# Full-width loading and splitting of the low-rank gate weights, whole score batches on the tensor engine, a reordered norm, and fewer warm-up matmuls

A Trainium2 kernel in raw Bass, reviewed for correctness before it was run.

## The reference

~~~python
import jax, jax.numpy as jnp
from jax import lax
import numpy as np
D_MODEL = 1024
BATCH = 1
SEQ = 256
DEPTH = 2
CONV_CH = 512
CONV_K = 3
GLA_HEADS = 4
GLA_DK = 64
GLA_DV = 128
GLA_KW = GLA_HEADS * GLA_DK
GLA_VW = GLA_HEADS * GLA_DV
GLA_RANK = 16
GLA_TAU = 16.0
GLA_CHUNK = 64
N_BRANCH = 2
IN_SIZES = (CONV_CH, CONV_CH, CONV_CH, GLA_KW, GLA_KW, GLA_VW, GLA_VW, GLA_RANK, D_MODEL, D_MODEL)
IN_COLS = 3 * CONV_CH + 2 * GLA_KW + 2 * GLA_VW + GLA_RANK + 2 * D_MODEL
D_FF = 2816
N_EXPERTS = 8
TOP_K = 2
D_FF_EXPERT = 3584
N_DENSE = (DEPTH + 1) // 2
N_MOE = DEPTH // 2
EPS = 1e-6
kernel_name = "hybrid_conv_gla_moe_block"
def rmsnorm(x, g):
    xf = x.astype(jnp.float32)
    y = xf * lax.rsqrt(jnp.mean(xf * xf, axis=-1, keepdims=True) + EPS)
    return (y * g.astype(jnp.float32)).astype(x.dtype)
def short_conv(u, w):
    c = u.shape[-1]
    return lax.conv_general_dilated(u, w.astype(u.dtype)[:, None, :], window_strides=(1,),
                                    padding=[(CONV_K - 1, 0)],
                                    dimension_numbers=("NWC", "WIO", "NWC"),
                                    feature_group_count=c)
def gla(q, k, v, log_a):
    bn, t, h, dk = q.shape
    dv = v.shape[-1]
    L = GLA_CHUNK
    n = t // L
    def to_chunks(z):
        return z.astype(jnp.float32).reshape(bn, n, L, h, z.shape[-1]).transpose(1, 0, 3, 2, 4)
    qc, kc, vc, gc = (to_chunks(z) for z in (q * (dk ** -0.5), k, v, log_a))
    causal = jnp.tril(jnp.ones((L, L), dtype=bool))
    def step(S, inp):
        q_, k_, v_, g_ = inp
        b = jnp.cumsum(g_, axis=-2)
        o_inter = jnp.einsum("bhlk,bhkv->bhlv", q_ * jnp.exp(b), S)
        diff = b[:, :, :, None, :] - b[:, :, None, :, :]
        decay = jnp.exp(jnp.where(causal[:, :, None], diff, -jnp.inf))
        scores = jnp.einsum("bhik,bhjk,bhijk->bhij", q_, k_, decay)
        o = o_inter + jnp.einsum("bhij,bhjv->bhiv", scores, v_)
        b_last = b[:, :, -1:, :]
        S = jnp.exp(b_last[:, :, 0, :])[..., None] * S + jnp.einsum(
            "bhjk,bhjv->bhkv", k_ * jnp.exp(b_last - b), v_)
        return S, o
    S0 = jnp.zeros((bn, h, dk, dv), jnp.float32)
    _, o = lax.scan(step, S0, (qc, kc, vc, gc))
    return o.transpose(1, 0, 3, 2, 4).reshape(bn, t, h, dv)
def token_mixer(hn, w_in, w_a2, b_a, conv_w, gla_norm_g, w_branch, w_out):
    bn, t, _ = hn.shape
    p = hn @ w_in
    idx, acc = [], 0
    for s in IN_SIZES[:-1]:
        acc += s
        idx.append(acc)
    xc, gb_c, gc_c, q, k, v, g_out, a_low, gate_a, gate_b = jnp.split(p, idx, axis=-1)
    y_a = gb_c * short_conv(gc_c * xc, conv_w)
    log_a = jax.nn.log_sigmoid((a_low @ w_a2 + b_a).astype(jnp.float32)) / GLA_TAU
    o = gla(q.reshape(bn, t, GLA_HEADS, GLA_DK), k.reshape(bn, t, GLA_HEADS, GLA_DK),
            v.reshape(bn, t, GLA_HEADS, GLA_DV), log_a.reshape(bn, t, GLA_HEADS, GLA_DK))
    o = rmsnorm(o, gla_norm_g).astype(hn.dtype).reshape(bn, t, GLA_VW)
    y_b = o * jax.nn.silu(g_out)
    ya_d = y_a @ w_branch[0]
    yb_d = y_b @ w_branch[1]
    merged = jax.nn.sigmoid(gate_a) * ya_d + jax.nn.sigmoid(gate_b) * yb_d
    return merged @ w_out
def swiglu(h, w_gate, w_up, w_down):
    return (jax.nn.silu(h @ w_gate) * (h @ w_up)) @ w_down
def moe(h, w_router, w_gate, w_up, w_down):
    logits = (h @ w_router).astype(jnp.float32)
    top_l, top_i = lax.top_k(logits, TOP_K)
    top_w = jax.nn.softmax(top_l, axis=-1)
    gates = jnp.sum(jax.nn.one_hot(top_i, N_EXPERTS, dtype=jnp.float32) * top_w[..., None],
                    axis=-2).astype(h.dtype)
    y = jnp.zeros_like(h)
    for e in range(N_EXPERTS):
        y = y + gates[..., e:e + 1] * swiglu(h, w_gate[e], w_up[e], w_down[e])
    return y
def setup_inputs(seed: int = 0) -> dict:
    key = jax.random.key(seed)
    ks = jax.random.split(key, 24)
    f32 = jnp.float32
    def nrm(k, shape, fan_in):
        return jax.random.normal(k, shape, f32) * (fan_in ** -0.5)
    def gain(k, shape):
        return 1.0 + 0.02 * jax.random.normal(k, shape, f32)
    return {
        "x": jax.random.normal(ks[0], (BATCH, SEQ, D_MODEL), f32),
        "ln1_g": gain(ks[1], (DEPTH, D_MODEL)),
        "w_in": nrm(ks[2], (DEPTH, D_MODEL, IN_COLS), D_MODEL),
        "w_a2": nrm(ks[3], (DEPTH, GLA_RANK, GLA_KW), GLA_RANK),
        "b_a": 0.1 * jax.random.normal(ks[4], (DEPTH, GLA_KW), f32),
        "conv_w": nrm(ks[5], (DEPTH, CONV_K, CONV_CH), CONV_K),
        "gla_norm_g": gain(ks[6], (DEPTH, GLA_DV)),
        "w_branch": nrm(ks[7], (DEPTH, N_BRANCH, CONV_CH, D_MODEL), CONV_CH),
        "w_out": nrm(ks[8], (DEPTH, D_MODEL, D_MODEL), D_MODEL),
        "ln2_g": gain(ks[9], (DEPTH, D_MODEL)),
        "ffn_w_gate": nrm(ks[10], (N_DENSE, D_MODEL, D_FF), D_MODEL),
        "ffn_w_up": nrm(ks[11], (N_DENSE, D_MODEL, D_FF), D_MODEL),
        "ffn_w_down": nrm(ks[12], (N_DENSE, D_FF, D_MODEL), D_FF),
        "w_router": nrm(ks[13], (N_MOE, D_MODEL, N_EXPERTS), D_MODEL),
        "moe_w_gate": nrm(ks[14], (N_MOE, N_EXPERTS, D_MODEL, D_FF_EXPERT), D_MODEL),
        "moe_w_up": nrm(ks[15], (N_MOE, N_EXPERTS, D_MODEL, D_FF_EXPERT), D_MODEL),
        "moe_w_down": nrm(ks[16], (N_MOE, N_EXPERTS, D_FF_EXPERT, D_MODEL), D_FF_EXPERT),
        "final_g": gain(ks[17], (D_MODEL,)),
    }
def reference(x, ln1_g, w_in, w_a2, b_a, conv_w, gla_norm_g, w_branch, w_out, ln2_g,
              ffn_w_gate, ffn_w_up, ffn_w_down, w_router, moe_w_gate, moe_w_up, moe_w_down,
              final_g):
    for l in range(DEPTH):
        x = x + token_mixer(rmsnorm(x, ln1_g[l]), w_in[l], w_a2[l], b_a[l], conv_w[l],
                            gla_norm_g[l], w_branch[l], w_out[l])
        h = rmsnorm(x, ln2_g[l])
        j = l // 2
        if l % 2 == 0:
            x = x + swiglu(h, ffn_w_gate[j], ffn_w_up[j], ffn_w_down[j])
        else:
            x = x + moe(h, w_router[j], moe_w_gate[j], moe_w_up[j], moe_w_down[j])
    return rmsnorm(x, final_g)
_drawn_inputs = setup_inputs
def setup_inputs(seed=0):
    import zlib
    import numpy as np
    out = dict(_drawn_inputs(seed))
    spreads = {}
    factors = {}
    for name, (base, spread) in spreads.items():
        noise = np.random.default_rng([zlib.crc32(name.encode()), seed]).standard_normal(out[name].shape)
        drawn = base * np.exp(spread * noise) if base else spread * noise
        out[name] = __import__('jax').numpy.asarray(drawn.astype(out[name].dtype))
    for name, factor in factors.items():
        out[name] = (out[name] * factor).astype(out[name].dtype)
    return out
~~~

## The kernel before

This version passed the check below.

Parts that the change does not touch are left out, as marked.

~~~python
from contextlib import ExitStack
import numpy as np
import concourse.bass as bass
from concourse import mybir
F32 = mybir.dt.float32
F32R = mybir.dt.float32r
I32 = mybir.dt.int32
ALU = mybir.AluOpType
ACT = mybir.ActivationFunctionType
AX = mybir.AxisListType
P = 128
D = 1024
SEQ = 256
TB = SEQ // P
KT = D // P
DEPTH = 2
CONV = 512
CB = CONV // P
TAPS = 3
HEADS = 4
DK = 64
DV = 128
KW = HEADS * DK
VW = HEADS * DV
HP = HEADS // 2
RANK = 16
TAU = 16.0
L = 64
NCH = SEQ // L
FF = 2816
NE = 8
TOPK = 2
FFE = 3584
EPS = 1e-6
LEVELS = [32, 16, 8, 4, 2, 1]
NL = len(LEVELS)
CHUNK = 2048
PIECE = CHUNK // 2
R = 6
R2 = 2 * R
H = 6
C_X, C_GB, C_GC = 0, CONV, 2 * CONV
C_Q = 3 * CONV
C_K = C_Q + KW
C_V = C_K + KW
C_GO = C_V + VW
C_AL = C_GO + VW
C_GA = C_AL + RANK
C_GBR = C_GA + D
WIN = ([("q", C_Q), ("k", C_K), ("v0", C_V), ("v1", C_V + 256), ("xc0", C_X), ("xc1", C_X + 256),
# ... lines 51 to 53 left out
MIX_CHUNKS = 1 + len(WIN) + 4 + 4
MIX_PIECES = 2 * MIX_CHUNKS
UNIT_NAMES = (["alow"] + [w[0] for w in WIN] + [f"ya{n}" for n in range(4)] + [f"yb{n}" for n in range(4)]
              + [f"wo{n}" for n in range(4)])
UNIT = {name: n for n, name in enumerate(UNIT_NAMES)}
UNIT_PIECES = {"alow": 2, **{w[0]: 4 + 2 * n for n, w in enumerate(WIN)}, "ya0": 44, "ya1": 44, "ya2": 46, "ya3": 46,
               "yb0": 48, "yb1": 48, "yb2": 50, "yb3": 50, "wo0": 56, "wo1": 56, "wo2": 58, "wo3": 58}
N_TURNED = 10
STEPS = FF // 256
FFN_PIECES = 6 * STEPS
ESTEPS = FFE // 512
ITEM_CHUNKS = 6 * ESTEPS
ITEM_PIECES = 2 * ITEM_CHUNKS
SLOTS = 128
EXTRA = (SEQ * TOPK) // (SLOTS + 1)
MAX_ITEMS = NE + EXTRA
MIX_BASE = [0, MIX_PIECES + FFN_PIECES]
FFN_BASE = MIX_PIECES
MOE_BASE = 2 * MIX_PIECES + FFN_PIECES
assert H == 6 and R == 6 and (ITEM_CHUNKS % R, ITEM_PIECES % H, ITEM_CHUNKS // R % 2) == (0, 0, 1)
K_ID, K_PW = 0, 128
K_BASE = K_PW + HEADS
K_TRI, K_ONE, K_IOTA, K_RESET = (K_BASE + P * n for n in range(4))
K_LVL = K_RESET + SEQ
K_REV = K_LVL + (NL + 1) * L
K_EID = K_REV + NE
K_END = K_EID + NE
# ... lines 81 to 96 left out
def trunk(nc, x_d, ln1_d, w_in_d, w_a2_d, small_d, gla_g_d, w_br_d, w_out_d, ln2_d, fg_d, fu_d, fd_d,
          w_r_d, eg_d, eu_d, ed_d, fin_d, const_d, out_d):
    with ExitStack() as ctx:
        def sb(name, shape, dt=F32):
            return ctx.enter_context(nc.sbuf_tensor(name, shape, dt))
        def sem(name):
            return ctx.enter_context(nc.semaphore(name))
        bank = [ctx.enter_context(nc.psum_tensor(f"bank{n}", [P, 512], F32)) for n in range(8)]
        WORK = 16904
        mem = sb("mem", [P, R * CHUNK + WORK])
        def raw(slot, first=0, size=CHUNK):
            if isinstance(slot, int):
                return mem[:, slot * CHUNK + first:slot * CHUNK + first + size]
# ... lines 110 to 131 left out
        wr_raw = sb("wr_raw", [P, KT, NE])
        def carve(at, *shape):
            n = int(np.prod(shape))
            flat = mem[:, R * CHUNK + at:R * CHUNK + at + n]
# ... lines 136 to 155 left out
        KEPT = WORK - 4096
# ... lines 157 to 213 left out
        stored = sem("stored")
        def later(ap, size):
            return ap.rearrange("p (n s m) -> p n s m", s=2, m=size)[:, :, 1, :]
        def unit_read(l, name):
# ... lines 218 to 220 left out
            if name[0] == "v":
                return v_done, 2 * l + int(name[1]) + 1
            if kind in ("xc", "gc", "gb", "go"):
                return {"xc": xc_done, "gc": gc_done, "gb": ya_made, "go": silu_done}[kind], 2 * l + n + 1
            if kind in ("ga", "gr"):
                return gate_done, 8 * l + 4 * (kind == "gr") + n + 1
            return {"ya": pa_done, "yb": pb_done}[kind], 4 * l + n + 1
        NORM_TURNED = [N_TURNED * (n // 2) + 6 * (n % 2) for n in range(4)]
        GATHER = (7, 0, 1, 7)
        def columns_used(q, *aps):
            if q not in [b + n for b in MIX_BASE for n in range(2)]:
                return aps
            return [ap.rearrange("p (k n) -> p k n", k=4)[:, :, 0:P] for ap in aps]
        def slot_of(c):
            return c % R + (R if c >= MOE_BASE // 2 else 0)
        def ring_half(n, i, r=0):
            return (i + r + (n // R + 1)) % 2
        block = ctx.enter_context(nc.Block())
        @block.sync
        def _(sp):
            def load(c, src, wait=None):
                if wait is not None:
                    sp.wait_ge(lo_done, wait)
                elif c >= R:
                    sp.wait_ge(lo_done, 2 * (c - R) + 2)
                dst = raw(c % R).rearrange("p (k n) -> p k n", k=src.shape[1])[:, :, 0:src.shape[2]]
                sp.dma_start(dst, src).then_inc(raw_in[c % R], 16)
            def rows(w, k0, nk, c0, ncol):
                return w[k0 * P:(k0 + nk) * P, c0:c0 + ncol].rearrange("(k p) n -> p k n", p=P)
            def load_gain(n, src):
                if n:
                    sp.wait_ge(hn_done, 4 * n)
                sp.dma_start(gain[:, :], src.partition_broadcast(P)).then_inc(gain_in, 16)
            for t in range(TB):
                sp.dma_start(x[:, t, :], x_d[0, t * P:(t + 1) * P, :]).then_inc(x_in[t], 16)
            sp.dma_start(const[:, 0:K_BASE], const_d[:, 0:K_BASE]).then_inc(base_in, 16)
            load_gain(0, ln1_d[0])
            load(0, rows(w_in_d[0], 0, KT, C_AL, P))
            load(1, rows(w_in_d[0], 0, KT, WIN[0][1], 256))
            sp.dma_start(small[:, :, :], small_d.rearrange("l p n -> p l n")).then_inc(mix_in, 16)
            sp.dma_start(wa2[:, :, :], w_a2_d.rearrange("l r n -> r l n")).then_inc(mix_in, 16)
            load(2, rows(w_in_d[0], 0, KT, WIN[1][1], 256))
            sp.dma_start(const[:, K_BASE:K_END], const_d[:, K_BASE:K_END]).then_inc(params_in, 16)
            sp.dma_start(glag[:, :, :], gla_g_d.partition_broadcast(P)).then_inc(params_in, 16)
            sp.dma_start(wr_raw[:, :, :], w_r_d[0].rearrange("(k p) e -> p k e", p=P)).then_inc(params_in, 16)
            for l in range(DEPTH):
                c = MIX_BASE[l] // 2
                if l:
                    load(c, rows(w_in_d[l], 0, KT, C_AL, P))
                c += 1
                for n, (_, col) in enumerate(WIN):
                    if l == 0 and n < 2:
                        continue
                    load(c + n, rows(w_in_d[l], 0, KT, col, 256))
                    if n == 12:
                        load_gain(2 * l + 1, ln2_d[l])
                c += len(WIN)
                for br in range(2):
# ... lines 279 to 284 left out
                if l == 0:
# ... lines 286 to 288 left out
                    with sp.Fori(0, (STEPS - 1) // 2) as r:
                        for s in range(2):
                            for n in range(3):
# ... lines 292 to 295 left out
                                else:
                                    w = w.rearrange("(m k p) n -> m p k n", p=P, k=2)[bass.ds(2 * r + s, 1)]
                                load(cc, w.rearrange("m p k n -> (m p) k n"), wait=12 * r + 2 * (cc - R) + 2)
                    load(c + 3 * STEPS - 1, rows(fd_d[0], 2 * (STEPS - 1), 2, 0, D))
                    load_gain(2, ln1_d[1])
            c = MOE_BASE // 2
            def load_slot(n, i, src, r=0):
                count = ITEM_CHUNKS * i + 6 * r + c + n
                sp.wait_ge(lo_done, 2 * (count - R2) + 2)
                sp.wait_ge(raw_in[(c + n) % R], 16 * (ITEM_CHUNKS // R * i + r + (c + n) // R))
                slot = ring_half(n, i, r) * R + (c + n) % R
                sp.dma_start(raw(slot).rearrange("p (k n) -> p k n", k=src.shape[1]), src
                             ).then_inc(raw_in[(c + n) % R], 16)
            def load_item(e, i):
                def gate_up(w, half, col):
                    w = w[0].rearrange("e (k p) n -> e p k n", p=P)[bass.ds(e, 1), :, 4 * half:4 * half + 4, col]
                    return w.rearrange("m p k n -> (m p) k n")
                def down(first):
                    w = ed_d[0].rearrange("e (k p) n -> e p k n", p=P)[bass.ds(e, 1), :, first]
                    return w.rearrange("m p k n -> (m p) k n")
# ... lines 316 to 340 left out
        def _(act):
# ... lines 342 to 347 left out
            def split(q, turn=None, used=None, slot=None):
                c = q // 2
                if q % 2 == 0:
                    act.wait_ge(raw_in[c % R], 16 * (c // R + 1) if turn is None else turn)
                if used is not None:
                    act.wait_ge(piece_used, used)
                elif q >= H:
                    act.wait_ge(piece_used, q - H + 1)
                src = raw(slot_of(c) if slot is None else slot, q % 2 * PIECE, PIECE)
                hi, src = columns_used(q, w_hi[:, q % H, :], src)
                nc.scalar.copy(hi, src).then_inc(hi_done, 1)
            def until(q):
                while cur[0] < q:
                    n = cur[0]
                    split(n)
                    cur[0] += 1
            def full(l, name):
                act.wait_ge(piece_used, MIX_BASE[l] + UNIT_PIECES[name])
                return bank[UNIT[name] % 4]
            def norm_squares(n, parts, done=0):
                for p in parts:
                    if n == 0:
# ... lines 370 to 375 left out
                    nc.scalar.activation(hn[:, p // 2, cols], x[:, p // 2, cols], ACT.Square,
                                         accum_out=ss[:, p:p + 1]).then_inc(sq_done, 1)
            def norm_transposed(n, parts):
                for m in parts:
                    act.wait_ge(turned, NORM_TURNED[n] + m + 1)
                    nc.scalar.copy(xt_hi[:, 2 * m:2 * m + 2, :],
                                   bank[4 * (n % 2) + m][:, :].rearrange("p (k t) -> p k t", k=2)).then_inc(th_done, 1)
            for l in range(DEPTH):
                base = MIX_BASE[l]
                def after(chunk, base=base):
                    until(base + 2 * chunk + 2 + H)
                if l == 0:
                    norm_squares(0, range(4))
                else:
                    norm_squares(2, range(4))
                norm_transposed(2 * l, (0, 1))
                until(base + 1)
                norm_transposed(2 * l, (2, 3))
                until(base + H)
                after(1)
                src = full(l, "q")
                nc.scalar.mul(qT[:, :, :], src[:, :].rearrange("p (b t) -> p b t", b=HP), DK ** -0.5).then_inc(q_done, 1)
                after(2)
                src = full(l, "k")
                nc.scalar.copy(kT[:, :, :], src[:, :].rearrange("p (b t) -> p b t", b=HP)).then_inc(k_done, 1)
                act.wait_ge(abs_done, l + 1)
                step(nc.scalar.activation(la[:, :, :], la[:, :, :], ACT.Exp, scale=-1.0))
# ... lines 403 to 420 left out
                act.wait_ge(ya_made, 2 * l + 2)
                nc.scalar.copy(ya_hi[:, :, :], cv[:, :, :]).then_inc(ya_h, 1)
                for n in range(2):
                    after(11 + n)
# ... lines 425 to 448 left out
                for n in range(2):
                    after(23 + n)
                    for m in range(2):
                        act.wait_ge(mg_made, 4 * l + 2 * n + m + 1)
                        kk = 4 * n + 2 * m
                        nc.scalar.copy(xt_hi[:, kk:kk + 2, :], gate[:, 1, kk:kk + 2, :]).then_inc(mg_h, 1)
                until(base + MIX_PIECES + H - 4)
                norm_squares(2 * l + 1, (0, 1))
# ... lines 457 to 460 left out
                if l == 0:
                    act.wait_ge(params_in, 48)
                    nc.scalar.copy(wr_hi[:, :, :], wr_raw[:, :, :]).then_inc(wr_h, 1)
                    q0 = FFN_BASE
                    until(q0 + 2 + H)
# ... lines 466 to 468 left out
                    act.wait_ge(hf_done, 1)
                    nc.scalar.copy(fh_hi[:, 0, :, :], hf[:, 0, :].rearrange("p (k t) -> p k t", k=2)).then_inc(fh_h, 1)
                    with act.Fori(0, (STEPS - 1) // 2) as r:
                        for s in range(2):
                            first = q0 + 4 + 6 * s
                            def loop_split(lo, hi, first=first):
                                for n in range(lo, hi):
                                    q = first + H + n
                                    split(q, turn=16 * r + 16 * (q // 2 // R + 1), used=12 * r + q - H + 1)
                            loop_split(0, 2)
                            act.wait_ge(piece_used, 12 * r + first + 2)
                            nc.scalar.activation(sg[:, :], bank[0][:, :], ACT.Silu).then_inc(sg_done, 1)
                            loop_split(2, 4)
# ... lines 482 to 486 left out
                    until(q0 + FFN_PIECES + H - 2)
            nc.scalar.copy(hn_hi[:, :, :], hn[:, :, :]).then_inc(hn_h, 1)
            act.wait_ge(dif_done, 1)
            nc.scalar.activation(rt[:, 64:66], rt[:, 66:68], ACT.Exp).then_inc(pex_done, 1)
# ... lines 491 to 495 left out
            def output_split(count):
                act.wait_ge(piece_used, count)
                for m in range(2):
                    nc.scalar.copy(ys_hi[:, 512 * m:512 * m + 512], bank[4 + m][:, :]).then_inc(ey_h, 1)
            gather_copies(1)
            act.wait_ge(routed, 1)
# ... lines 502 to 505 left out
            with act.Fori(0, n_items) as i:
                def item_split(lo, hi, r=None):
                    for n in range(lo, hi):
                        q = q0 + n
# ... lines 510 to 522 left out
                act.wait_ge(pt_full, i + 1)
                nc.scalar.copy(perm_t, bank[7][:, 0:SEQ]).then_inc(pt_done, 1)
                with act.Fori(0, ESTEPS - 1) as r:
                    item_split(10, 14, r)
                    act.wait_ge(t_full, ESTEPS * i + r + 1)
                    nc.scalar.copy(eh_hi[:, :, :], bank[6][:, :].rearrange("p (k s) -> p k s", k=4)).then_inc(eh_h, 1)
                    item_split(14, 16, r)
                    act.wait_ge(piece_used, ITEM_PIECES * i + 12 * r + q0 + 12)
                    nc.scalar.activation(sg[:, :], bank[0][:, :], ACT.Silu).then_inc(esg_done, 1)
                    item_split(16, 22, r)
                act.wait_ge(t_full, ESTEPS * i + ESTEPS)
                nc.scalar.copy(eh_hi[:, :, :], bank[6][:, :].rearrange("p (k s) -> p k s", k=4)).then_inc(eh_h, 1)
                item_split(ITEM_PIECES - 2, ITEM_PIECES)
                with act.If(n_items > i + 1):
# ... lines 537 to 540 left out
        def _(dve):
            cur = [0]
            chain = [0]
            def step(ins):
                chain[0] += 1
                ins.then_inc(dve_step, 1)
                dve.wait_ge(dve_step, chain[0])
            def split(q, done=None, slot=None):
                dve.wait_ge(hi_done, q + 1 if done is None else done)
                src = raw(slot_of(q // 2) if slot is None else slot, q % 2 * PIECE, PIECE)
                lo, src, hi = columns_used(q, w_lo[:, q % H, :], src, w_hi[:, q % H, :].bitcast(F32))
                nc.vector.tensor_tensor(lo, src, hi, ALU.subtract).then_inc(lo_done, 1)
            def until(q):
                while cur[0] < q:
                    n = cur[0]
                    split(n)
                    cur[0] += 1
            def full(l, name):
                dve.wait_ge(piece_used, MIX_BASE[l] + UNIT_PIECES[name])
                return bank[UNIT[name] % 4]
            def norm(n, add, between=None):
# ... lines 562 to 565 left out
                def mean_square(t):
                    dve.wait_ge(sq_half, 2 * n + t + 1)
                    dve.wait_ge(sq_done, 4 * n + 2 * t + 2)
                    nc.vector.scalar_tensor_tensor(out=ms[:, t:t + 1], in0=ss[:, 2 * t + 1:2 * t + 2], scalar=1.0 / D,
                                                   in1=ms[:, t:t + 1], op0=ALU.mult, op1=ALU.add).then_inc(ms_done, 1)
                def scaled(p):
                    t, cols = p // 2, slice(512 * (p % 2), 512 * (p % 2) + 512)
                    if p % 2 == 0:
                        dve.wait_ge(rs_done, 2 * n + t + 1)
                    if p == 0:
                        dve.wait_ge(gain_in, 16 * (n + 1))
                    nc.vector.scalar_tensor_tensor(out=hn[:, t, cols], in0=x[:, t, cols], scalar=rs[:, t:t + 1],
                                                   in1=gain[:, cols], op0=ALU.mult, op1=ALU.mult
                                                   ).then_inc(hn_done, 1)
                add(0)
                add(1)
                first_square(0)
                mean_square(0)
                if between is not None:
                    scaled(0)
                    between()
                add(2)
                add(3)
                first_square(1)
                scaled(0 if between is None else 1)
                mean_square(1)
                for p in range(1 if between is None else 2, 4):
                    scaled(p)
            def norm_transposed(n, parts):
                for m in parts:
                    dve.wait_ge(th_done, 4 * n + m + 1)
                    nc.vector.tensor_tensor(xt_lo[:, 2 * m:2 * m + 2, :],
                                            bank[4 * (n % 2) + m][:, :].rearrange("p (k t) -> p k t", k=2),
                                            xt_hi[:, 2 * m:2 * m + 2, :].bitcast(F32), ALU.subtract
                                            ).then_inc(tl_done, 1)
            def residual_add(p, src, n):
                t, cols = p // 2, slice(512 * (p % 2), 512 * (p % 2) + 512)
                nc.vector.tensor_tensor(x[:, t, cols], x[:, t, cols], src[:, :], ALU.add).then_inc(x_new, 1)
            nc.vector.memset(zeros[:, :].bitcast(F32), 0.0).then_inc(init_done, 1)
            nc.vector.memset(keys[:, :, :], 0.0)
            nc.vector.memset(gates[:, :, :], 0.0)
            step(nc.vector.memset(perm_t.bitcast(F32), 0.0))
            for l in range(DEPTH):
                base = MIX_BASE[l]
                taps = small[:, l, 0:CB * TAPS].rearrange("p (b j) -> p b j", b=CB)
                bias = small[:, l, CB * TAPS:CB * TAPS + HP]
                def after(chunk, base=base):
                    until(base + 2 * chunk + 2 + H)
                if l == 0:
                    norm(0, lambda p: None)
                else:
                    def add_ffn(p):
                        if p < 3:
                            dve.wait_ge(y_full, 1 + (1, 1, 2)[p])
                        else:
                            dve.wait_ge(piece_used, FFN_BASE + FFN_PIECES)
                        residual_add(p, bank[4 + p], 2)
                    norm(2, add_ffn)
                norm_transposed(2 * l, (0, 1))
                until(base + 1)
                norm_transposed(2 * l, (2, 3))
                until(base + H)
                src = full(l, "alow")
                nc.vector.tensor_copy(al[0:RANK, :], src[0:RANK, 0:SEQ]).then_inc(al_done, 1)
                after(0)
                after(1)
# ... lines 632 to 660 left out
                for j in range(TAPS):
# ... lines 662 to 668 left out
                    step(ins)
                def scores(batch):
                    h, first = batch // 2, 4 * (batch % 2)
                    if batch == 0:
                        step(nc.vector.memset(sc[:, :, :, :], 0.0))
                    dve.wait_ge(sc_full, 4 * l + batch + 1)
                    for m in range(first, min(first + 4, NL + 1)):
                        mask = const[:, K_LVL + m * L:K_LVL + (m + 1) * L].bitcast(I32)
# ... lines 677 to 742 left out
                for n in range(2):
                    dve.wait_ge(yt_h, 2 * l + n + 1)
                    nc.vector.tensor_tensor(yb_lo[:, 2 * n:2 * n + 2, :],
                                            bank[4 + n][:, :].rearrange("p (b t) -> p b t", b=2),
                                            yb_hi[:, 2 * n:2 * n + 2, :].bitcast(F32), ALU.subtract).then_inc(yt_l, 1)
                after(22)
                branch_a(1)
                for n in range(2):
# ... lines 751 to 765 left out
                    for m in range(2):
                        kk = 4 * n + 2 * m
                        dve.wait_ge(mg_h, 4 * l + 2 * n + m + 1)
                        nc.vector.tensor_tensor(xt_lo[:, kk:kk + 2, :], gate[:, 1, kk:kk + 2, :],
                                                xt_hi[:, kk:kk + 2, :].bitcast(F32), ALU.subtract).then_inc(mg_l, 1)
                until(base + MIX_PIECES + H - 4)
                def add_mixer(p, l=l):
                    t, half = p // 2, p % 2
                    if t == 0:
                        dve.wait_ge(y_full, 3 * l + 1)
                    else:
                        dve.wait_ge(piece_used, MIX_BASE[l] + MIX_PIECES - 2 + 2 * half)
                    residual_add(p, bank[UNIT[f"wo{2 * half + t}"] % 4], 2 * l + 1)
                norm(2 * l + 1, add_mixer, lambda: until(MIX_BASE[l] + MIX_PIECES + H - 3))
                norm_transposed(2 * l + 1, (0, 1))
                until(base + MIX_PIECES + H - 2)
                norm_transposed(2 * l + 1, (2, 3))
                if l == 0:
                    until(base + MIX_PIECES + H)
                    def hidden(count, s, used):
                        dve.wait_ge(sg_done, count)
                        dve.wait_ge(piece_used, used)
                        nc.vector.tensor_tensor(hf[:, s, :], sg[:, :], bank[1][:, :], ALU.mult).then_inc(hf_done, 1)
                        dve.wait_ge(fh_h, count)
                        nc.vector.tensor_tensor(fh_lo[:, s, :, :], hf[:, s, :].rearrange("p (k t) -> p k t", k=2),
                                                fh_hi[:, s, :, :].bitcast(F32), ALU.subtract).then_inc(fh_l, 1)
                    dve.wait_ge(wr_h, 1)
                    nc.vector.tensor_tensor(wr_lo[:, :, :], wr_raw[:, :, :], wr_hi[:, :, :].bitcast(F32), ALU.subtract
# ... lines 794 to 834 left out
            pick(lg, m2, one2)
            nc.vector.tensor_tensor(dif, m2, m1, ALU.subtract).then_inc(dif_done, 1)
            nc.vector.tensor_tensor(mask, one1, one2, ALU.add).then_inc(mask_done, 1)
            dve.wait_ge(rank_full, 1)
# ... lines 839 to 874 left out
            def output_split(count):
                for m in range(2):
                    dve.wait_ge(ey_h, count + m + 1)
                    nc.vector.tensor_tensor(ys_lo[:, 512 * m:512 * m + 512], bank[4 + m][:, :],
                                            ys_hi[:, 512 * m:512 * m + 512].bitcast(F32), ALU.subtract).then_inc(ey_l, 1)
            def residual(n, count, i):
                t, half = n // 2, n % 2
# ... lines 882 to 902 left out
            with dve.Fori(0, n_items) as i:
                def item_split(lo, hi, r=None):
                    for n in range(lo, hi):
                        done = ITEM_PIECES * i + q0 + n + 1
# ... lines 907 to 923 left out
                def hidden_lo(count):
                    dve.wait_ge(eh_h, count)
                    nc.vector.tensor_tensor(eh_lo[:, :, :], bank[6][:, :].rearrange("p (k s) -> p k s", k=4),
                                            eh_hi[:, :, :].bitcast(F32), ALU.subtract).then_inc(eh_l, 1)
                hidden(ESTEPS * i + 1, ITEM_PIECES * i + q0 + 8)
                dve.wait_ge(pt_full, i + 1)
# ... lines 930 to 943 left out
        def _(pool):
# ... lines 945 to 955 left out
            for l in range(DEPTH):
                root(2 * l)
                for h in range(HP):
# ... lines 959 to 971 left out
                    if h == 0:
                        pool.wait_ge(q_done, l + 1)
                        pool.wait_ge(k_done, l + 1)
                        if l:
                            pool.wait_ge(o_full, TB * l)
                    nc.gpsimd.tensor_tensor(kdT[:, h, :], kT[:, h, :], ex[:, NL, :], ALU.mult).then_inc(kd_made, 1)
                    if h == 0:
                        pool.wait_ge(eb_done, l + 1)
                        nc.gpsimd.tensor_tensor(qiT[:, :, :], qT[:, :, :], eb[:, :, :], ALU.mult).then_inc(qi_done, 1)
                    if h:
                        pool.wait_ge(sc_full, 4 * l + 2)
                    for n in range(NL):
                        nc.gpsimd.tensor_tensor(later(qe[:, n, :], LEVELS[n]), later(qT[:, h, :], LEVELS[n]),
# ... lines 985 to 1007 left out
        def _(pe):
            def mm(out, lhs, rhs, first=False, last=False):
                return nc.tensor.matmul(out, lhs, rhs, start=first, stop=last, skip_group_check=True)
            def mm3(out, sta, mov, first=False, last=False):
                mm(out, sta[0], mov[0], first)
                mm(out, sta[0], mov[1])
                return mm(out, sta[1], mov[0], False, last)
            def piece(q, done=None):
                pe.wait_ge(lo_done, q + 1 if done is None else done)
                return w_hi[:, q % H, :], w_lo[:, q % H, :]
            def pair(p, f):
# ... lines 1019 to 1051 left out
            def tokens(out, q0):
                for half in range(2):
# ... lines 1054 to 1056 left out
                        for t in range(TB):
                            ins = mm3(out[:, t * 256:(t + 1) * 256],
                                      (xt_hi[:, kk, t * P:(t + 1) * P], xt_lo[:, kk, t * P:(t + 1) * P]),
                                      pair(w, lambda a: a[:, k, :]), kk == 0 and t == 0, kk == KT - 1 and t == TB - 1)
                    ins.then_inc(piece_used, 1)
            def keep_warm(count):
                for _ in range(count):
                    mm(bank[7][:, :], zeros[:, :], zeros[:, 0:1].to_broadcast([P, 512]), True, True)
            pe.wait_ge(init_done, 1)
            keep_warm(19)
            pe.wait_ge(base_in, 16)
            for l in range(DEPTH):
                base = MIX_BASE[l]
                norm_transposed(2 * l)
                if l == 0:
                    keep_warm(8)
                out = claim(l, "alow")
                channels(out, base, 1, ready=8 * l)
                def win(n, base=base, l=l):
                    name = WIN[n][0]
                    out = claim(l, name)
                    f = tokens if name[:2] in ("v0", "v1", "go") else channels
                    f(out, base + 2 + 2 * n)
                win(0)
                pe.wait_ge(al_done, l + 1)
                if l == 0:
                    pe.wait_ge(mix_in, 32)
                else:
                    pe.wait_ge(sc_done, 4 * l)
                for h in range(HP):
                    ins = nc.tensor.matmul(bank[4][:, h * SEQ:(h + 1) * SEQ], wa2[:, l, h * P:(h + 1) * P],
                                           al[0:RANK, :], start=True, stop=True)
                ins.then_inc(z_full, 1)
                for n in range(1, 10):
                    win(n)
                def scores(batch, parts=(0, 1)):
                    h, first = batch // 2, 4 * (batch % 2)
                    if batch == 0:
                        pe.wait_ge(z_read, l + 1)
                    if 4 * l + batch:
                        pe.wait_ge(sc_done, 4 * l + batch)
                    pe.wait_ge(qk_done, HP * l + h + 1)
                    for m in range(first + 2 * parts[0], min(first + 2 * parts[-1] + 2, NL + 1)):
                        for c in range(NCH):
                            for a in range(2):
                                rows = slice(a * DK, (a + 1) * DK)
                                cols = slice(c * L, (c + 1) * L)
                                if m < NL:
                                    lhs, rhs, width = ke[rows, m, cols], later(qe[rows, m, cols], LEVELS[m]), L // 2
                                else:
                                    lhs, rhs, width = kT[rows, h, cols], qT[rows, h, cols], L
                                at = (m - first) * TB * L + c // 2 * width
                                ins = nc.tensor.matmul(bank[4 + a][(c % 2) * L:(c % 2 + 1) * L, at:at + width], lhs, rhs,
                                                       start=True, stop=True)
                    if parts[-1] == 1:
                        ins.then_inc(sc_full, 1)
                win(10)
                for n in (11, 12, 13):
                    win(n)
                    scores((n - 11) // 2, ((n - 11) % 2,))
                    if n == 12:
                        pe.wait_ge(kd_made, HP * l + HP)
                        pe.wait_ge(ya_l, l + 1)
                        if l:
                            pe.wait_ge(yb_done, TB * l)
                        for t in range(TB):
                            for h in range(HP):
                                at = (t * HP + h) * P
                                ins = nc.tensor.transpose(bank[7][:, at:at + P], kdT[:, h, t * P:(t + 1) * P], ident)
# ... lines 1126 to 1130 left out
                        for a in range(2):
                            rows = slice((c % 2) * L, (c % 2 + 1) * L)
                            head = 2 * h + a
                            at = (c // 2 * 2 + h) * DV
                            ins = nc.tensor.matmul(bank[6 + c % 2][a * DK:(a + 1) * DK, at:at + DV],
                                                   kd[rows, c // 2, h, a * DK:(a + 1) * DK],
                                                   v[rows, c // 2, head * DV:(head + 1) * DV], start=True, stop=True)
                ins.then_inc(inc_full, 1)
                win(14)
                scores(1, (1,))
                for n in (15, 16, 17, 18):
                    win(n)
                    if n in (16, 17):
                        scores(2, (n - 16,))
                    elif n == 18:
                        scores(3)
                win(19)
                pe.wait_ge(sc_done, 4 * (l + 1))
                pe.wait_ge(st_done, l + 1)
                pe.wait_ge(qi_done, l + 1)
                for t in range(TB):
                    for head in range(HEADS):
                        for c in range(2):
                            rows = slice(c * L, (c + 1) * L)
                            cols = slice(head * DV, (head + 1) * DV)
                            ins = mm(bank[6 + t][rows, cols], sc[rows, t, head, :], v[rows, t, cols], head == 0)
                ins.then_inc(o_part, 1)
                for a in range(2):
# ... lines 1159 to 1169 left out
                    if a == 0:
                        ins.then_inc(o_part, 1)
                def branch(q0, y, first, names, l=l):
                    outs = [claim(l, name) for name in names]
                    for half in range(2):
                        w = pair(piece(q0 + half), lambda a: a.rearrange("p (k n) -> p k n", k=2))
                        for k in range(2):
                            kk = 2 * half + k
                            if first is not None and k == 0:
                                pe.wait_ge(yt_l, first + half + 1)
                            for b in range(4):
                                ins = mm3(outs[b // 2][:, b % 2 * SEQ:(b % 2 + 1) * SEQ],
# ... lines 1182 to 1269 left out
                            if (t, half) in ((0, 1), (1, 0)):
                                ins.then_inc(y_full, 1)
            pe.wait_ge(wr_l, 1)
            for k in range(KT):
                if k % 2 == 0:
                    pe.wait_ge(tl_done, 12 + k // 2 + 1)
                ins = mm3(bank[0][0:NE, 0:SEQ], (wr_hi[:, k, :], wr_lo[:, k, :]), (xt_hi[:, k, :], xt_lo[:, k, :]),
                          k == 0, k == KT - 1)
            ins.then_inc(lg_full, 1)
            keep_warm(3)
            pe.wait_ge(lt_done, 1)
            for t in range(TB):
                ins = nc.tensor.transpose(bank[1][:, t * NE:(t + 1) * NE], lt[:, t * P:(t + 1) * P], ident[0:NE, 0:NE])
            ins.then_inc(lg_full, 1)
            keep_warm(12)
            pe.wait_ge(mask_done, 1)
            masks = rt[:, 80:96].rearrange("p (b e) -> p b e", b=TB)
            tri = const[:, K_TRI:K_TRI + P]
            nc.tensor.matmul(bank[5][:, 0:NE], tri, masks[:, 0, :], start=True, stop=True)
            nc.tensor.matmul(bank[5][:, NE:2 * NE], tri, masks[:, 1, :], start=True, stop=False)
            nc.tensor.matmul(bank[5][:, NE:2 * NE], ones, masks[:, 0, :], start=False, stop=True)
            nc.tensor.matmul(bank[5][:, 2 * NE:3 * NE], ones, masks[:, 0, :], start=True, stop=False)
            nc.tensor.matmul(bank[5][:, 2 * NE:3 * NE], ones, masks[:, 1, :], start=False, stop=True
                             ).then_inc(rank_full, 1)
            keep_warm(4)
            def gather(m, src):
                for d in range(4):
                    dd = 4 * (m % 2) + d
                    for t in range(TB):
                        ins = mm(bank[GATHER[m]][:, d * SLOTS:(d + 1) * SLOTS], src[:, t, dd * P:(dd + 1) * P],
                                 perm[:, t, :], d == 0 and t == 0, d == 3 and t == TB - 1)
                ins.then_inc(gather_full, 1)
            def clear_output():
                for m in range(2):
                    ins = mm(bank[4 + m][:, :], zeros[:, :], zeros[:, 0:1].to_broadcast([P, 512]), True)
                return ins
            def scatter(first, i, lo_count, gathered=True):
                for n in (first, first + 1):
                    t, half = n // 2, n % 2
# ... lines 1309 to 1395 left out
def kernel(**inputs):
# ... lines 1397 to 1408 left out
    args = [nc.dram_tensor(name, value.shape, F32, kind="ExternalInput").ap() for name, value in arrays.items()]
    args.append(nc.dram_tensor("out_0_dram", (1, SEQ, D), F32, kind="ExternalOutput").ap())
# ... lines 1411 to 1414 left out
~~~

## The change

The change simplifies the two-layer block. The a_low weight chunk is loaded and split at its full 256 columns like every other chunk, so the special case for its two pieces disappears. Each batch of GLA score matmuls is issued in one go after windows 11, 13, 16 and 18, rather than in halves spread between windows. In the norm that follows the mixer, the first scaled part is written after the second token block's residual adds. Several runs of warm-up matmuls are shortened or dropped.

~~~diff
--- before.py
+++ after.py
@@ -226,12 +226,8 @@
                 return gate_done, 8 * l + 4 * (kind == "gr") + n + 1
             return {"ya": pa_done, "yb": pb_done}[kind], 4 * l + n + 1
         NORM_TURNED = [N_TURNED * (n // 2) + 6 * (n % 2) for n in range(4)]
         GATHER = (7, 0, 1, 7)
-        def columns_used(q, *aps):
-            if q not in [b + n for b in MIX_BASE for n in range(2)]:
-                return aps
-            return [ap.rearrange("p (k n) -> p k n", k=4)[:, :, 0:P] for ap in aps]
         def slot_of(c):
             return c % R + (R if c >= MOE_BASE // 2 else 0)
         def ring_half(n, i, r=0):
             return (i + r + (n // R + 1)) % 2
@@ -242,9 +238,9 @@
                 if wait is not None:
                     sp.wait_ge(lo_done, wait)
                 elif c >= R:
                     sp.wait_ge(lo_done, 2 * (c - R) + 2)
-                dst = raw(c % R).rearrange("p (k n) -> p k n", k=src.shape[1])[:, :, 0:src.shape[2]]
+                dst = raw(c % R).rearrange("p (k n) -> p k n", k=src.shape[1])
                 sp.dma_start(dst, src).then_inc(raw_in[c % R], 16)
             def rows(w, k0, nk, c0, ncol):
                 return w[k0 * P:(k0 + nk) * P, c0:c0 + ncol].rearrange("(k p) n -> p k n", p=P)
             def load_gain(n, src):
@@ -254,9 +250,9 @@
             for t in range(TB):
                 sp.dma_start(x[:, t, :], x_d[0, t * P:(t + 1) * P, :]).then_inc(x_in[t], 16)
             sp.dma_start(const[:, 0:K_BASE], const_d[:, 0:K_BASE]).then_inc(base_in, 16)
             load_gain(0, ln1_d[0])
-            load(0, rows(w_in_d[0], 0, KT, C_AL, P))
+            load(0, rows(w_in_d[0], 0, KT, C_AL, 256))
             load(1, rows(w_in_d[0], 0, KT, WIN[0][1], 256))
             sp.dma_start(small[:, :, :], small_d.rearrange("l p n -> p l n")).then_inc(mix_in, 16)
             sp.dma_start(wa2[:, :, :], w_a2_d.rearrange("l r n -> r l n")).then_inc(mix_in, 16)
             load(2, rows(w_in_d[0], 0, KT, WIN[1][1], 256))
@@ -265,9 +261,9 @@
             sp.dma_start(wr_raw[:, :, :], w_r_d[0].rearrange("(k p) e -> p k e", p=P)).then_inc(params_in, 16)
             for l in range(DEPTH):
                 c = MIX_BASE[l] // 2
                 if l:
-                    load(c, rows(w_in_d[l], 0, KT, C_AL, P))
+                    load(c, rows(w_in_d[l], 0, KT, C_AL, 256))
                 c += 1
                 for n, (_, col) in enumerate(WIN):
                     if l == 0 and n < 2:
                         continue
@@ -353,10 +349,9 @@
                     act.wait_ge(piece_used, used)
                 elif q >= H:
                     act.wait_ge(piece_used, q - H + 1)
                 src = raw(slot_of(c) if slot is None else slot, q % 2 * PIECE, PIECE)
-                hi, src = columns_used(q, w_hi[:, q % H, :], src)
-                nc.scalar.copy(hi, src).then_inc(hi_done, 1)
+                nc.scalar.copy(w_hi[:, q % H, :], src).then_inc(hi_done, 1)
             def until(q):
                 while cur[0] < q:
                     n = cur[0]
                     split(n)
@@ -383,12 +378,9 @@
             for l in range(DEPTH):
                 base = MIX_BASE[l]
                 def after(chunk, base=base):
                     until(base + 2 * chunk + 2 + H)
-                if l == 0:
-                    norm_squares(0, range(4))
-                else:
-                    norm_squares(2, range(4))
+                norm_squares(2 * l, range(4))
                 norm_transposed(2 * l, (0, 1))
                 until(base + 1)
                 norm_transposed(2 * l, (2, 3))
                 until(base + H)
@@ -547,10 +539,10 @@
                 dve.wait_ge(dve_step, chain[0])
             def split(q, done=None, slot=None):
                 dve.wait_ge(hi_done, q + 1 if done is None else done)
                 src = raw(slot_of(q // 2) if slot is None else slot, q % 2 * PIECE, PIECE)
-                lo, src, hi = columns_used(q, w_lo[:, q % H, :], src, w_hi[:, q % H, :].bitcast(F32))
-                nc.vector.tensor_tensor(lo, src, hi, ALU.subtract).then_inc(lo_done, 1)
+                nc.vector.tensor_tensor(w_lo[:, q % H, :], src, w_hi[:, q % H, :].bitcast(F32),
+                                        ALU.subtract).then_inc(lo_done, 1)
             def until(q):
                 while cur[0] < q:
                     n = cur[0]
                     split(n)
@@ -581,25 +573,24 @@
                 add(1)
                 first_square(0)
                 mean_square(0)
                 if between is not None:
-                    scaled(0)
                     between()
                 add(2)
                 add(3)
                 first_square(1)
-                scaled(0 if between is None else 1)
+                scaled(0)
                 mean_square(1)
-                for p in range(1 if between is None else 2, 4):
+                for p in range(1, 4):
                     scaled(p)
             def norm_transposed(n, parts):
                 for m in parts:
                     dve.wait_ge(th_done, 4 * n + m + 1)
                     nc.vector.tensor_tensor(xt_lo[:, 2 * m:2 * m + 2, :],
                                             bank[4 * (n % 2) + m][:, :].rearrange("p (k t) -> p k t", k=2),
                                             xt_hi[:, 2 * m:2 * m + 2, :].bitcast(F32), ALU.subtract
                                             ).then_inc(tl_done, 1)
-            def residual_add(p, src, n):
+            def residual_add(p, src):
                 t, cols = p // 2, slice(512 * (p % 2), 512 * (p % 2) + 512)
                 nc.vector.tensor_tensor(x[:, t, cols], x[:, t, cols], src[:, :], ALU.add).then_inc(x_new, 1)
             nc.vector.memset(zeros[:, :].bitcast(F32), 0.0).then_inc(init_done, 1)
             nc.vector.memset(keys[:, :, :], 0.0)
@@ -618,9 +609,9 @@
                         if p < 3:
                             dve.wait_ge(y_full, 1 + (1, 1, 2)[p])
                         else:
                             dve.wait_ge(piece_used, FFN_BASE + FFN_PIECES)
-                        residual_add(p, bank[4 + p], 2)
+                        residual_add(p, bank[4 + p])
                     norm(2, add_ffn)
                 norm_transposed(2 * l, (0, 1))
                 until(base + 1)
                 norm_transposed(2 * l, (2, 3))
@@ -774,9 +765,9 @@
                     if t == 0:
                         dve.wait_ge(y_full, 3 * l + 1)
                     else:
                         dve.wait_ge(piece_used, MIX_BASE[l] + MIX_PIECES - 2 + 2 * half)
-                    residual_add(p, bank[UNIT[f"wo{2 * half + t}"] % 4], 2 * l + 1)
+                    residual_add(p, bank[UNIT[f"wo{2 * half + t}"] % 4])
                 norm(2 * l + 1, add_mixer, lambda: until(MIX_BASE[l] + MIX_PIECES + H - 3))
                 norm_transposed(2 * l + 1, (0, 1))
                 until(base + MIX_PIECES + H - 2)
                 norm_transposed(2 * l + 1, (2, 3))
@@ -1062,15 +1053,13 @@
             def keep_warm(count):
                 for _ in range(count):
                     mm(bank[7][:, :], zeros[:, :], zeros[:, 0:1].to_broadcast([P, 512]), True, True)
             pe.wait_ge(init_done, 1)
-            keep_warm(19)
+            keep_warm(16)
             pe.wait_ge(base_in, 16)
             for l in range(DEPTH):
                 base = MIX_BASE[l]
                 norm_transposed(2 * l)
-                if l == 0:
-                    keep_warm(8)
                 out = claim(l, "alow")
                 channels(out, base, 1, ready=8 * l)
                 def win(n, base=base, l=l):
                     name = WIN[n][0]
@@ -1088,16 +1077,16 @@
                                            al[0:RANK, :], start=True, stop=True)
                 ins.then_inc(z_full, 1)
                 for n in range(1, 10):
                     win(n)
-                def scores(batch, parts=(0, 1)):
+                def scores(batch):
                     h, first = batch // 2, 4 * (batch % 2)
                     if batch == 0:
                         pe.wait_ge(z_read, l + 1)
                     if 4 * l + batch:
                         pe.wait_ge(sc_done, 4 * l + batch)
                     pe.wait_ge(qk_done, HP * l + h + 1)
-                    for m in range(first + 2 * parts[0], min(first + 2 * parts[-1] + 2, NL + 1)):
+                    for m in range(first, min(first + 4, NL + 1)):
                         for c in range(NCH):
                             for a in range(2):
                                 rows = slice(a * DK, (a + 1) * DK)
                                 cols = slice(c * L, (c + 1) * L)
@@ -1107,14 +1096,14 @@
                                     lhs, rhs, width = kT[rows, h, cols], qT[rows, h, cols], L
                                 at = (m - first) * TB * L + c // 2 * width
                                 ins = nc.tensor.matmul(bank[4 + a][(c % 2) * L:(c % 2 + 1) * L, at:at + width], lhs, rhs,
                                                        start=True, stop=True)
-                    if parts[-1] == 1:
-                        ins.then_inc(sc_full, 1)
+                    ins.then_inc(sc_full, 1)
                 win(10)
                 for n in (11, 12, 13):
                     win(n)
-                    scores((n - 11) // 2, ((n - 11) % 2,))
+                    if n != 12:
+                        scores((n - 11) // 2)
                     if n == 12:
                         pe.wait_ge(kd_made, HP * l + HP)
                         pe.wait_ge(ya_l, l + 1)
                         if l:
@@ -1136,15 +1125,12 @@
                                                    kd[rows, c // 2, h, a * DK:(a + 1) * DK],
                                                    v[rows, c // 2, head * DV:(head + 1) * DV], start=True, stop=True)
                 ins.then_inc(inc_full, 1)
                 win(14)
-                scores(1, (1,))
                 for n in (15, 16, 17, 18):
                     win(n)
-                    if n in (16, 17):
-                        scores(2, (n - 16,))
-                    elif n == 18:
-                        scores(3)
+                    if n % 2 == 0:
+                        scores(n // 2 - 6)
                 win(19)
                 pe.wait_ge(sc_done, 4 * (l + 1))
                 pe.wait_ge(st_done, l + 1)
                 pe.wait_ge(qi_done, l + 1)
@@ -1275,9 +1261,8 @@
                     pe.wait_ge(tl_done, 12 + k // 2 + 1)
                 ins = mm3(bank[0][0:NE, 0:SEQ], (wr_hi[:, k, :], wr_lo[:, k, :]), (xt_hi[:, k, :], xt_lo[:, k, :]),
                           k == 0, k == KT - 1)
             ins.then_inc(lg_full, 1)
-            keep_warm(3)
             pe.wait_ge(lt_done, 1)
             for t in range(TB):
                 ins = nc.tensor.transpose(bank[1][:, t * NE:(t + 1) * NE], lt[:, t * P:(t + 1) * P], ident[0:NE, 0:NE])
             ins.then_inc(lg_full, 1)
@@ -1290,9 +1275,8 @@
             nc.tensor.matmul(bank[5][:, NE:2 * NE], ones, masks[:, 0, :], start=False, stop=True)
             nc.tensor.matmul(bank[5][:, 2 * NE:3 * NE], ones, masks[:, 0, :], start=True, stop=False)
             nc.tensor.matmul(bank[5][:, 2 * NE:3 * NE], ones, masks[:, 1, :], start=False, stop=True
                              ).then_inc(rank_full, 1)
-            keep_warm(4)
             def gather(m, src):
                 for d in range(4):
                     dd = 4 * (m % 2) + d
                     for t in range(TB):
~~~

## The check

The check is the build for the chip, then a run in the instruction-level simulator with its race detector on. The run must end, and the outputs must be finite and agree with the reference within bounds. The ways it can end:

A. it passes
B. a data race: two accesses to the same memory (SBUF, PSUM or DRAM) that nothing orders, a PSUM bank conflict among them
C. a semaphore race: a wait that different increments can meet, or an increment or clear that is not ordered with a wait and can change what the wait sees
D. deadlock or hang: instructions wait on each other for ever, whether the build finds the cycle, the simulator stops, or the run times out
E. NaN or inf turns up in an output or on the way
F. wrong values: finite, but they differ from the reference by more than the check allows
G. a read of memory that was never written or still holds another tile's data, or an access out of bounds
H. the build refuses the kernel: no space, an operand or instruction that the hardware rules do not allow, or a check of the builder such as low-precision accumulation
I. the chip stops the program with an error

## The review, before the run

**Score batches (most moved code).**
- Before, the PE issued batch 0 after windows 11 and 12, batch 1 after 13 and 14, batch 2 after 16 and 17, and batch 3 after 18.
- Now `(n - 11) // 2` gives 0 at n=11 and 1 at n=13, and `n // 2 - 6` gives 2 at 16 and 3 at 18. Each batch runs once.
- `range(first, min(first + 4, NL + 1))` covers m = 0..3 for even batches and 4..6 for odd ones, the same levels as the two halves. `sc_full` rises four times per layer, as the vector engine's `4 * l + batch + 1` needs.
- The PE waits (`z_read`, `sc_done`, `qk_done`) stay at the same windows, because the old first halves already held them. Only matmuls and `sc_full` increments move, and only earlier, so no new wait cycle arises here.

An earlier signal could drop an ordering that a consumer relied on.
- Batch 0's signal no longer implies window 12. Batch 1's no longer implies the state matmuls or window 14.
- Pool's `pool.wait_ge(sc_full, 4 * l + 2)` protects `qe`/`ke` of head pair 0. Their last reads are m=4,5 of batch 1, before the signal; m=6 reads `kT`/`qT`.
- The kdT transposes at n=12 precede batch 1 in PE order, and `kd_made` for h=1 comes before Pool's wait. There is no cycle.
- Banks 4 and 5: z is guarded by `z_read`, and each later batch by `sc_done, 4 * l + batch`. Column offsets are unchanged.

**Norm order.**
- With `between`, the order is now add 0, add 1, first_square(0), mean_square(0), between, add 2, add 3, first_square(1), scaled(0), mean_square(1), scaled 1..3. Each part is still scaled once, so `hn_done` rises by four.
- `between` splits up to piece base+60. Its ACT split needs `piece_used` base+55, which comes from the output projection and not from `hn`.
- `add_mixer` for t=1 needs base+56 and base+58, also independent of `hn`. The PE's transposes simply see `hn_done` later.
- scaled(0) still waits for `rs_done` and `gain_in`. The first comes after the squares, so ACT's scratch write of `hn` and the residual write of `x` are ordered before it.
- For layer 1, piece base+60 is the third expert piece, so its load must not wait on `hn_done`. That load is among the lines left out. This is the least trusted place. Its visible waits are on `lo_done` and `raw_in`, and nothing suggests a need for scaled(0).

**a_low chunk.**
- `C_AL` is 3072, so the load reads columns 3072..3327 of 5136, in bounds. The source is [128, 8, 256] and fills the 2048-element slot exactly.
- Dropping the destination slice is right if every chunk holds 2048 elements. The visible loads are 8x256 or 2x1024.
- ACT and DVE handle all 1024 elements of a piece, all written by the DMA. `piece_used`, `hi_done` and `lo_done` guard them as for any piece. The row stride stays 256, so the matmul reads the same weights.

**Warm-up matmuls.**
- They write zeros to bank 7 and signal nothing. The first gather into bank 7 sets start at d=0, t=0. The Trainium skill's PSUM page says such a matmul clears the written-bits of the whole bank over the quadrants it writes, so no later result needs the zeros.
- a_low shares bank 0 with the layer-0 transposes. The `ready` argument to `channels` points to a wait on `tl_done`, so the warm-up run did not provide this order.

**Small edits.**
- `norm_squares(2 * l, range(4))` equals both old branches.
- `residual_add` loses an unused argument, and both visible callers are updated. A hidden three-argument call or a hidden use of `columns_used` would stop the build, but nothing visible suggests one.

**Numerics.** The same products and sums are formed; only the schedule changes.

Chances: A 0.87, B 0.04, C 0.01, D 0.04, E 0.005, F 0.01, G 0.01, H 0.015, I 0.00.

Forecast: A

## The result

The version passed the check.

## Which parts matter

Each of these was run through the same check:

- the change without its part at lines 230 to 258 (from `def columns_used(q, *aps):`) of the kernel before: read memory that it had not written, or went out of bounds ("RuntimeError: Attempt to read data for sbuf tensor mem (id: 6) accessed memory that's partially uninitialized")
- the change without its part at lines 1092 to 1112 (from `def scores(batch, parts=(0, 1)):`) of the kernel before: passed the check

## Why

**Full-width a_low chunk.** This is the part that the runs pin down. `raw` is a view of `mem`, and a piece is 1024 elements: four k-rows of 256 columns. ACT now copies the whole piece with `nc.scalar.copy(w_hi[:, q % H, :], src)`, so the load must fill all 256 columns. `load(0, rows(w_in_d[0], 0, KT, C_AL, 256))` does.

In the first leave-out run, layer 0 keeps the load of `P` columns and the sliced destination, while both splits stay full width. Columns 128..255 of each k-row in slot 0 are then still unwritten when chunk 0 is split. The run stopped with "accessed memory that's partially uninitialized" on `mem`. The first split of that chunk is piece 0, at `until(base + 1)` with base 0. The message does not name the instruction, but this read fits it.

The extra columns do no harm. C_AL is 3072, so the load ends at column 3328 of 5136. `al` takes only `src[0:RANK, 0:SEQ]`, and the row stride is still 256. Reuse of a split slot stays behind `act.wait_ge(piece_used, q - H + 1)`. Reuse of a raw slot stays behind `sp.wait_ge(lo_done, 2 * (c - R) + 2)`.

For layer 1 the load is line 269 of the kernel before, so that run did not restore it. Its chunk is 62, in slot 2, which earlier chunks have filled. A narrow load there, with the sliced destination, would leave stale columns rather than unwritten ones, and might go unnoticed (not run).

**Score batches.** The calls give batches 0 and 1 at n = 11 and 13, and 2 and 3 at n = 16 and 18. `range(first, min(first + 4, NL + 1))` covers levels 0..3 or 4..6. `sc_full` rises four times per layer, as before.

The second leave-out run passed. It restores only the definition with `parts=(0, 1)`. The new calls take that default, which gives the same range and one increment per batch. The run therefore shows the signature to be neutral. It does not test the moved calls apart from the rest.

The early signal for batch 1 matters to Pool. Pool rewrites `qe` for h=1 behind `pool.wait_ge(sc_full, 4 * l + 2)`, and the last matmul that reads `qe` for head pair 0 is m=5 of batch 1. In PE order, `pe.wait_ge(kd_made, HP * l + HP)` at n=12 comes before batch 1. In Pool order, the last `kd_made` increment comes before its `sc_full` wait, so neither waits for the other in a ring. Moving that increment below the wait would deadlock (not run).

**Norm order.** `scaled(0)` now follows `add(2)`, `add(3)` and `first_square(1)`. It still waits for `rs_done`. It reads and writes token block 0, while the adds write block 1 of `x`. Each part is scaled once, so `hn_done` still rises by four. A range that kept starting at 2 would have left part 1 unscaled (not run).

**Warm-up matmuls.** `keep_warm` writes zeros to bank 7 and increments nothing. The first gather into bank 7 has `start` at `d == 0 and t == 0`. By the Trainium skill's page "PSUM — Partial Sum Buffer", that clears the written-bits of the whole bank in the quadrants written, so the later column groups overwrite.

**Not settled.** The norm order, the new score calls and the warm-up counts were never run apart. The loads of the first expert chunks, the `ready` wait in `channels` and ACT's work around the norm are left out above. That they hold rests on the pass of the whole version.

## On a chip

The pass says nothing of speed. The Trainium skill's page "TensorE: Matmul & The Clock Gate" says the array drops to half clock after about 3.4 µs of idleness, so dropping `keep_warm(8)`, `keep_warm(3)` and `keep_warm(4)` may slow the matmuls that follow; nothing shown measures it.

## The review in hindsight

The forecast was right. For the scores the deciding step was "The PE waits (`z_read`, `sc_done`, `qk_done`) stay at the same windows", together with the PE and Pool orders around `kd_made`. For the a_low chunk it was "all 1024 elements of a piece, all written by the DMA", which is the very condition whose absence stopped the first leave-out run.

One gap remains. The review notes that the DMA writes all that the splits read, but does not say that the load and the splits must change together. It could have said that a 128-column load under the new split leaves half of slot 0 unwritten in layer 0.

Its doubt about the load of the expert piece at base+60 was fair, since those lines are left out. The pass shows that no wait there formed a cycle. Its worry over a hidden three-argument `residual_add` or a hidden use of `columns_used` was answered by the build.

## What to carry to other kernels

When a special case for a narrow tile is removed, check the load and every reader together: a reader widened without its load reads bytes that the load did not write, which are unwritten in a fresh slot, as in the first leave-out run, and stale in a reused one. When a producer's signal moves earlier, list what each waiter on it overwrites, and find the last read of those bytes before the new signal. When a leave-out run passes, see whether the restored code still differs under the new calls; here the default argument made it the same.
